# A change to a kernel

A Trainium2 kernel in raw Bass for eight cores. Each change is traced through the code before it is run; then its result is given, and at the end why.

## The inputs

From the reference program:

~~~python
D_MODEL = 1024
BATCH = 32
SEQ = 2048
DEPTH = 1
POOL_WIDTH = D_MODEL // 2
POOL_WINDOWS = (2, 4, 8, 16)
POOL_GROUP = POOL_WIDTH // len(POOL_WINDOWS)
N_HEADS = 8
HEAD_DIM = 64
N_KV_GROUPS = 2
HEADS_PER_GROUP = N_HEADS // N_KV_GROUPS
ATTN_WIDTH = N_HEADS * HEAD_DIM
KV_WIDTH = N_KV_GROUPS * HEAD_DIM
CMP_BLOCK = 32
CMP_STRIDE = 16
CMP_HIDDEN = 256
SEL_BLOCK = 64
N_SELECT = 8
WINDOW = 512
Q_CHUNK = 64
N_BRANCH = 3
IN_WIDTH = POOL_WIDTH + ATTN_WIDTH + 6 * KV_WIDTH + N_BRANCH * N_HEADS + 2 * D_MODEL
N_GROUPS = 4
EXPERTS_PER_GROUP = 8
N_EXPERTS = N_GROUPS * EXPERTS_PER_GROUP
TOP_K_IN_GROUP = 2
EXPERT_FF = 512
EPS = 1e-6
NEG = -1e30
FORCE_SCORE = 1e4
kernel_name = 'hybrid_pool_nsa_hmoe_block'
def setup_inputs(seed: int = 0) -> dict:
    key = jax.random.key(seed)
    ks = jax.random.split(key, 26)
    L, D, f32 = DEPTH, D_MODEL, jnp.float32
    nrm = lambda k, shape: jax.random.normal(k, shape, f32)
    lin = lambda k, shape, fan: nrm(k, shape) * fan ** -0.5
    return {
        'x': nrm(ks[0], (BATCH, SEQ, D)),
        'c': nrm(ks[1], (BATCH, D)),
        'ada_w': 0.5 * lin(ks[2], (L, D, 6 * D), D),
        'ada_b': 0.02 * nrm(ks[3], (L, 6 * D)),
        'norm1_g': 1.0 + 0.02 * nrm(ks[4], (L, D)),
        'w_in': lin(ks[5], (L, D, IN_WIDTH), D),
        'pool_w': lin(ks[6], (L, len(POOL_WINDOWS), POOL_GROUP, POOL_GROUP), POOL_GROUP),
        'pool_scale': 1.0 + 0.1 * nrm(ks[7], (L, POOL_WIDTH)),
        'cmp_pos': 0.02 * nrm(ks[8], (L, 2, CMP_BLOCK, HEAD_DIM)),
        'cmp_w1': lin(ks[9], (L, 2, CMP_BLOCK * HEAD_DIM, CMP_HIDDEN), CMP_BLOCK * HEAD_DIM),
        'cmp_b1': 0.02 * nrm(ks[10], (L, 2, CMP_HIDDEN)),
        'cmp_w2': lin(ks[11], (L, 2, CMP_HIDDEN, HEAD_DIM), CMP_HIDDEN),
        'w_up_pool': lin(ks[12], (L, POOL_WIDTH, D), POOL_WIDTH),
        'w_up_attn': lin(ks[13], (L, ATTN_WIDTH, D), ATTN_WIDTH),
        'w_out': lin(ks[14], (L, D, D), D),
        'norm2_g': 1.0 + 0.02 * nrm(ks[15], (L, D)),
        'router_g_w': lin(ks[16], (L, D, N_GROUPS), D),
        'router_g_b': 0.01 * nrm(ks[17], (L, N_GROUPS)),
        'router_e_w': lin(ks[18], (L, D, N_EXPERTS), D),
        'router_e_b': 0.01 * nrm(ks[19], (L, N_EXPERTS)),
        'exp_w_gate': lin(ks[20], (L, N_EXPERTS, D, EXPERT_FF), D),
        'exp_w_up': lin(ks[21], (L, N_EXPERTS, D, EXPERT_FF), D),
        'exp_w_down': lin(ks[22], (L, N_EXPERTS, EXPERT_FF, D), EXPERT_FF),
        'final_g': 1.0 + 0.02 * nrm(ks[23], (D,)),
    }
~~~

## The kernel

This version passes the check below. Parts that the changes do not touch are left out, as marked.

~~~python
import numpy as np
from contextlib import ExitStack
import concourse.bass as bass
import concourse.mybir as mybir
from concourse.bass_utils import run_bass_kernel_spmd
F32 = mybir.dt.float32
BF16 = mybir.dt.bfloat16
U8 = mybir.dt.uint8
I32 = mybir.dt.int32
U32 = mybir.dt.uint32
AF = mybir.ActivationFunctionType
ALU = mybir.AluOpType
AX = mybir.AxisListType
D = 1024
S = 2048
NCORES = 8
# ... lines 17 to 23 left out
class Prog:
# ... lines 25 to 49 left out
    def emit(self, eng, fn, reads=(), writes=(), sem=None):
        if self.plan:
            return
        is_dma = sem is not None
        if not is_dma:
            sem = 'c_' + eng
            inc = 1
        else:
            self.sem(sem)
            inc = 16
        waits = {}
        def need(dep, raw):
            s, v, e, d = dep
            if (not d) and e == eng and eng == 'pe':
                return
            if d and is_dma and (not raw) and s == sem:
                return
            if self.known[eng].get(s, 0) >= v:
                return
            waits[s] = max(waits.get(s, 0), v)
        for r in reads:
            k = self._key(r)
            if k in self.lastw:
                need(self.lastw[k], True)
        for w in writes:
            k = self._key(w)
            if k in self.lastw:
                need(self.lastw[k], False)
            for dep in self.readers.get(k, {}).values():
                need(dep, False)
        for s, v in waits.items():
            self.known[eng][s] = v
        self.semcount[sem] += inc
        tick = self.semcount[sem]
        me = (sem, tick, eng, is_dma)
        self.ops[eng].append((list(waits.items()), fn, sem, inc))
        for r in reads:
            k = self._key(r)
            self.readers.setdefault(k, {})[(eng, sem)] = me
        for w in writes:
            k = self._key(w)
            self.lastw[k] = me
            self.readers[k] = {}
# ... lines 93 to 95 left out
        for eng in self.ENGS:
# ... lines 97 to 105 left out
    def fence(self, eng, keys):
# ... lines 107 to 109 left out
        for k in keys:
# ... lines 111 to 114 left out
            for s, v, e, d in deps:
                if self.known[eng].get(s, 0) < v:
                    waits[s] = max(waits.get(s, 0), v)
# ... lines 118 to 121 left out
    def run(self):
        nc = self.nc
        P = self
# ... lines 125 to 147 left out
class Ring:
    def __init__(self, P, slots):
        self.P = P
# ... lines 151 to 157 left out
    def get(self, loader):
        i = self.idx
        self.idx += 1
        if self.P.plan:
            self.seq.append(loader)
            return i, self.slots[i % NR]
        self.top_up()
        assert self.loaded > i, ("ring too many live chunks", i)
        return i, self.slots[i % NR]
    def done(self, i):
        if self.P.plan:
            return
        self.dead.add(i)
        self.top_up()
# ... lines 172 to 182 left out
def build(nseq):
    nc = bass.Bass("TRN2", target_bir_lowering=False)
    ntok = nseq * S
    def din(name, shape, dt=F32):
        return nc.dram_tensor(name, list(shape), dt, kind="ExternalInput").ap()
    x_d = din("x", [ntok, D])
    cT_d = din("cT", [128, 8, nseq])
    adaw_d = din("ada_wc", [24, 128, 2048])
    adabT_d = din("adabT", [128, 48])
    adabr_d = din("adab_r", [nseq, 4 * D])
    n2gr_d = din("n2g_r", [nseq, D])
    n1g_d = din("n1g", [128, 8])
    fgbc_d = din("fg_bc", [128, D])
    wch_d = din("wch", [NCH, 128, SLOT])
    poolw_d = din("pool_w_r", [128, 4, 128])
    psc_d = din("pscT", [128, 4])
    posT_d = din("posT", [128, 2, 16])
# ... lines 200 to 205 stand in the diff
    maskD_d = din("maskD", [128, 128])
    maskW_d = din("maskW", [128, 128])
    maskC_d = din("maskC", [128, 16, 128])
    e40_d = din("e40", [64, 2560])
    ptcur_d = din("ptcur", [128, 4, 128])
    ptfirst_d = din("ptfirst", [128, 4, 128])
    ptprev_d = din("ptprev", [128, 4, 128])
    ovl_d = din("ovl1", [128, 33])
    selv_d = din("selvalid", [128, 16, 32])
    selb_d = din("selbias", [128, 16, 32])
    tri_d = din("tri", [128, 128])
    tri32_d = din("tri32", [128, 32, 32])
    ebase_d = din("ebase", [128, 32])
    codes_d = din("codes", [128, 2, ntok // 128])
    thr_d = din("thr", [128, ntok // 128])
    brow_d = din("brow", [128, 2])
    wfirst_d = din("wfirst", [128, 12])
    y_d = nc.dram_tensor("y", [ntok, D], F32, kind="ExternalOutput").ap()
    NT = ntok // 128
    NB = 2 * NT + NEXP - 1
    NS = -(-NB // NL)
    NBR = NL * NS
    assert NBR <= 256
    ROWS = NEXP * NT + 256
    WB = 128 * 24576
    x1_d = nc.dram_tensor("x1s", [ntok, D], F32).ap()
    h2_d = nc.dram_tensor("h2s", [ntok, D], BF16).ap()
    yk_d = nc.dram_tensor("yks", [2 * ntok, D], F32).ap()
    wsc_d = nc.dram_tensor("wsc", [NEXP * WB], U8).ap()
# ... lines 235 to 240 stand in the diff
        def sb(name, shape, dt, stack=es):
            uniq[0] += 1
            return stack.enter_context(nc.sbuf_tensor(f"{name}_u{uniq[0]}", list(shape), dt))
        identb = sb("identb", [128, 128], BF16)
        identf = sb("identf_s", [128, 128], F32)
        wk = sb("wk", [128, NT, 2], F32)
# ... lines 247 to 249 left out
        codes = sb("codes_s", [128, 2, nseq * 16], F32)
        slotu = [sb(f'slotu{i}', [128, 8], U32) for i in range(2)]
        thr = sb("thr", [128, nseq * 16], F32)
        banks = [es.enter_context(nc.psum_tensor(f"bank{i}", [128, 512], F32)) for i in range(6)]
        ACCA = es.enter_context(nc.psum_tensor("ACCA", [128, 512], F32))
        ACCB = es.enter_context(nc.psum_tensor("ACCB", [128, 512], F32))
        R = Ring(P, [])
# ... lines 257 to 259 left out
        def PS():
            b = banks[P.nbank % 6]
# ... lines 262 to 264 left out
        def PSY():
            pools['y'] += 1
            return banks[4 + pools['y'] % 2]
        def PSA():
            pools['a'] += 1
            return banks[pools['a'] % 3]
        def PSD():
            pools['d'] += 1
            return banks[3 + pools['d'] % 3]
        def MM(out, lhsT, rhs, start=True, stop=True, rd=(), wr=()):
            P.emit('pe', lambda e: e.matmul(out, lhsT, rhs, start=start, stop=stop, skip_group_check=True), rd, wr)
        def TR(out, in_, ident, rd=(), wr=()):
            P.emit('pe', lambda e: e.transpose(out, in_, ident), rd, wr)
        def ACT(out, in_, func, rd=(), wr=(), **kw):
            P.emit('act', lambda e: e.activation(out=out, in_=in_, func=func, **kw), rd, wr)
        def ACOPY(out, in_, rd=(), wr=()):
            P.emit('act', lambda e: e.copy(out=out, in_=in_), rd, wr)
# ... lines 282 to 286 left out
        def TT(out, in0, in1, op, rd=(), wr=(), eng='dve'):
            P.emit(eng, lambda e: e.tensor_tensor(out=out, in0=in0, in1=in1, op=op), rd, wr)
        def STT(out, in0, scalar, in1, op0, op1, rd=(), wr=()):
            P.emit('dve', lambda e: e.scalar_tensor_tensor(out=out, in0=in0, scalar=scalar, in1=in1, op0=op0, op1=op1), rd, wr)
        def CP(out, in_, rd=(), wr=(), eng='dve'):
            P.emit(eng, lambda e: e.tensor_copy(out=out, in_=in_), rd, wr)
        def DMA(eng, out, in_, sem, rd=(), wr=()):
            P.emit(eng, lambda e: e.dma_start(out=out, in_=in_), rd, wr, sem=sem)
        def plainchunk(src, n):
            def loader(slot, si):
                DMA('pool', slot[:, 0:n], src[:, 0:n], f'ring{si}', (), [slot])
            return loader
        def wstream(c):
            n = 1120 if c in (2, 11) else 1536 if c >= 15 else 2048
            def loader(slot, si):
                if c not in stored:
                    stored.add(c)
                    DMA('pool', slot[:, 0:n], wch_d[c][:, 0:n], f'ring{si}', (), [slot])
                    DMA('sp', wst_d[c][:, 0:n], slot[:, 0:n], f'wst{si}', [slot], [('wst', c)])
                else:
                    DMA('sp', slot[:, 0:n], wst_d[c][:, 0:n], f'ringh{si}', [('wst', c)], [slot])
            return loader
        def V3(ap2d, a):
            return ap2d.rearrange("p (a b) -> p a b", a=a)
        def phase_a(ph):
            def a(name, shape, dt):
                return sb(name, shape, dt, ph)
# ... lines 314 to 318 left out
            ptprev = a("ptprev_s", [128, 4, 128], BF16)
            selvalid = a("selvalid_s", [128, 16, 32], BF16)
            selbiasc = a("selbias_s", [128, 16, 32], BF16)
            modT = a("modT", [128, 16, nseq], F32)
            s1T = a("s1T", [128, 8, nseq], F32)
            poolw = a("poolw_s", [128, 4, 128], BF16)
# ... lines 325 to 332 stand in the diff
            wfirst = a("wfirst_s", [128, 12], F32)
            g1bc = a("g1bc", [128, D], F32)
            s2bc = a("s2bc", [128, D], F32)
            sh2bc = a("sh2bc", [128, D], F32)
            ksr = [a(f"ksr{g}", [128, 2560], BF16) for g in range(2)]
            kwr = [a(f"kwr{g}", [128, 1536], BF16) for g in range(2)]
# ... lines 339 to 351 left out
            mixT = a("mixT", [128, 8, 512], BF16)
# ... lines 353 to 362 left out
            tmp4 = a('tmp4', [128, 2, 4, 32], F32)
            psc = a('psc', [128, 2, 32], F32)
            score = a('score', [128, 2, 32], F32)
            m8 = a('m8', [128, 2, 8], F32)
            selb = a('selb', [128, 2, 64], BF16)
            den = a('den', [128, 3, 2, 4], F32)
            coef = a('coef', [128, 3, 2, 4], F32)
            oattn = [a('oattn', [128, 512], BF16)] * 2
# ... lines 371 to 377 stand in the diff
            mhalf = a("mhalf", [128, 1], F32)
            rv2 = a("rv2", [128, 4], F32)
            ss2 = a("ss2", [128, 4], F32)
            lgs = [a(f'lg{i}', [128, 4, 36], F32) for i in range(2)]
            sm = a('sm', [128, 8, 4], F32)
            goh = a('goh', [128, 4, 4], F32)
            eg = a('eg', [128, 4, 4], F32)
            lesel = a('lesel', [128, 4, 8], F32)
            t8 = a('t8', [128, 4, 8], F32)
            o8 = a('o8', [128, 2, 4, 8], F32)
# ... lines 388 to 400 stand in the diff
            mrow = [h2t[0:nseq, :], s2bc[0:nseq, :]]
            brw = [x2[i][0:nseq, :] for i in range(2)]
            n2row = g1bc[0:nseq, :]
            def MS(ap, v, t):
                P.emit('dve', lambda e: e.memset(ap, v), (), [t])
# ... lines 406 to 413 left out
                MS(t[:], 1.0, t)
            DMA('pool', cT[:], cT_d, 'l_cT', (), [cT])
            DMA('pool', identb[:], identf_d, 'l_idb', (), [identb])
            for c in range(NR):
                R.warm(c)
# ... lines 419 to 425 stand in the diff
            late = [(posT, posT_d), (ptcur, ptcur_d), (ptfirst, ptfirst_d), (ptprev, ptprev_d), (poolw, poolw_d), (w2sb, w2r_d),
                    (maskD, maskD_d), (maskW, maskW_d), (selvalid, selv_d), (selbiasc, selb_d), (tri, tri_d)]
            for n_, (dst, src) in enumerate(late):
                DMA('pool', dst[:], src, f'lt{n_}', (), [dst])
            for p in range(2):
                for g in range(2):
                    DMA('pool', vcaug[p][:, g, 64:97], ovl_d, f'lo{p}{g}', (), [vcaug[p]])
            for m in range(5):
                o_ = m * 512
                DMA('pool', ksr[0][64:128, o_:o_ + 512], e40_d[:, o_:o_ + 512], f'le0{m}', (), [('ks', 0, m)])
                DMA('pool', ksr[1][0:64, o_:o_ + 512], e40_d[:, o_:o_ + 512], f'le1{m}', (), [('ks', 1, m)])
            def adac(j):
                return plainchunk(adaw_d[j], 2048)
            for j in range(8):
                ci, w = R.get(adac(j))
                wv = V3(w[:, 0:2048], 8)
                bk = PS()
                for fc in range(2):
                    for k in range(8):
                        MM(bk[:, fc * nseq:(fc + 1) * nseq], wv[:, k, fc * 128:(fc + 1) * 128], cT[:, k, :],
                           start=(k == 0), stop=(k == 7), rd=[w, cT], wr=[bk])
                R.done(ci)
                TT(modT[:, 2 * j:2 * j + 2, :], V3(bk[:, 0:2 * nseq], 2),
                   adabT[:, 2 * j:2 * j + 2].unsqueeze(2).broadcast_to([128, 2, nseq]), ALU.add, rd=[bk, adabT], wr=[modT])
# ... lines 450 to 455 stand in the diff
                P.emit('dve', lambda e: e.tensor_copy(out=base[1][:, 4, :], in_=ebase[:]), [ebase], [base[1]])
                MS(fill[:], PAD, fill)
# ... lines 458 to 463 stand in the diff
                    for q in range(4):
                        ci, w = R.get(adac(8 + q4 * 4 + q))
                        wv = V3(w[:, 0:2048], 8)
                        for k in range(8):
                            MM(bk[0:nseq, 0:256], cT[:, k, :], wv[:, k, :], start=(k == 0), stop=(k == 7), rd=[w, cT], wr=[bk])
                        R.done(ci)
                        cs = slice(q * 256, q * 256 + 256)
                        TT(mr[:, cs], bk[0:nseq, 0:256], br[:, cs], ALU.add, rd=[bk, br], wr=[mr])
                        yield 1.0
                    if q4 == 0:
                        TS(mr, mr, 0.5, None, ALU.mult, rd=[mr], wr=[mr])
# ... lines 475 to 481 stand in the diff
                for q in range(2):
                    casts.append((wsc3[e_][:, q * 12288:(q + 1) * 12288].bitcast(BF16), eall_d[e_][:, q * 6144:(q + 1) * 6144]))
            ncast = [0]
            def cast_some(n):
                for _ in range(n):
                    if ncast[0] < len(casts):
                        dst, src = casts[ncast[0]]
                        DMA('pool', dst, src, f'cast{ncast[0] % 6}', (), [('wsc', ncast[0])])
                        ncast[0] += 1
            def WC(c):
                return R.get(wstream(c))
            def mmcost(n):
                return max(n, 64) * 0.00043
            def d1_load(si, i):
                r0 = si * 512 + i * 128
                DMA('sp', xs[i % 2][:], x_d[r0:r0 + 128, :], f'xl{i % 2}', (), [xs[i % 2]])
            def gap(x):
                return ('gap', x)
# ... lines 500 to 508 left out
            def d1n3(si, pr):
                for j in range(2):
                    i = 2 * pr + j
                    TS(xn[j][:], xs[j][:], rv[:, i:i + 1], None, ALU.mult, rd=[xs[j], (rv.name, i)], wr=[xn[j]])
                    if pr == 0:
                        d1_load(si, i + 2)
            def d1(si, pre):
                b, st = divmod(si, 4)
                p = si % 2
# ... lines 518 to 522 left out
                for pr in range(2):
# ... lines 524 to 532 left out
                    for h in range(2):
# ... lines 534 to 538 left out
                        for c in range(4):
                            cc = 4 * h + c
                            o_, i_ = h1T[:, cc, pr * 256:(pr + 1) * 256], tv[h][:, c * 256:(c + 1) * 256]
# ... lines 542 to 579 left out
                for hp in range(2):
                    ca, w = WC(3 + hp)
                    wv = V3(w[:, 0:2048], 8)
# ... lines 583 to 593 left out
                for hp in range(2):
                    ca, w = WC(5 + hp)
                    wv = V3(w[:, 0:2048], 8)
                    for h2 in range(2):
# ... lines 598 to 601 left out
                        if hp == 0:
                            for g in range(2):
                                s_ = V3(bk[64 * g:64 * g + 64, :], 32)
                                ACOPY(KG[h2][0:64, 1:33, g, :], s_, rd=[bk], wr=[KG[h2]])
                                CP(KG[h2][64:128, 0:32, g, :], s_, rd=[bk], wr=[KG[h2]])
                        else:
                            kr, nm, m = (ksr, 'ks', 5) if h2 == 0 else (kwr, 'kw', 3)
                            o_ = (si % m) * 512
# ... lines 610 to 613 left out
                for g in range(4):
                    bk = PSY()
                    gs = slice(g * 128, (g + 1) * 128)
# ... lines 617 to 649 left out
                for kv in range(2):
# ... lines 651 to 655 left out
                    for qd in range(2):
                        ca, w = WC(7 + 2 * kv + qd)
                        wv = V3(w[:, 0:2048], 8)
# ... lines 659 to 681 left out
                    X, Y = xg_[:, :, :, 0:nb], tg_[:, :, :, 0:nb]
# ... lines 683 to 706 left out
            def att(si, ms):
# ... lines 708 to 794 left out
                for i in range(4):
# ... lines 796 to 822 left out
                    def S_(t):
                        br, g, kj, first, last = tasks[t]
# ... lines 825 to 827 left out
                        if br == 'win':
                            o_ = (sj % 3) * 512 + (kj % 4) * 128
                            MM(V3(bk[:, :], 4), kwr[g][:, o_:o_ + 128], rq_(g, i), rd=[('kw', g, sj % 3), (qz[g].name, i)], wr=[bk])
                        else:
                            o_ = (sj % 5) * 512 + (kj % 4) * 128
                            MM(V3(bk[:, :], 4), ksr[g][:, o_:o_ + 128], rq_(g, i), rd=[('ks', g, sj % 5), (qz[g].name, i)], wr=[bk])
                    def E_(t):
                        br, g, kj, first, last = tasks[t]
# ... lines 836 to 842 left out
                    def V_(t):
                        br, g, kj, first, last = tasks[t]
# ... lines 845 to 850 left out
                        for hh in range(4):
                            MM(accb[:, hh * 65:(hh + 1) * 65], pt[:, hh * 128:(hh + 1) * 128], va,
                               start=(first and hh == 0), stop=last, rd=[pt, key], wr=[accb])
                        if last:
                            dst = owin if br == 'win' else osel
                            ACOPY(dst[:, g].rearrange("p a b -> p (a b)"), accb[:, 0:260], rd=[accb], wr=[dst])
# ... lines 857 to 880 left out
            def d2_pre(si):
                for i in range(2):
                    r0 = si * 512 + i * 128
                    DMA('sp', x2[i % 2][:], x_d[r0:r0 + 128, :], f'x2l{i % 2}', (), [x2[i % 2]])
            def gates(si, nxt):
                b, st = divmod(si, 4)
                p = si % 2
                h1T = h1Ts[p]
                hk = [(h1T.name, 0), (h1T.name, 1)]
# ... lines 890 to 895 stand in the diff
                ns = 0
                for side in range(2):
                    srcT = ypl[p] if side == 0 else oaT[p]
                    sk_ = [(srcT.name, g) for g in range(4)] if side == 0 else [srcT]
                    for dc in range(8):
                        cm, wm = WC(15 + side * 8 + dc)
                        bkg = PSD()
                        for k in range(8):
                            MM(bkg[:, :], wm[:, k * 128:(k + 1) * 128], h1T[:, k, :], start=(k == 0), stop=(k == 7), rd=[wm] + hk, wr=[bkg])
                            yield mmcost(512)
                        sg_ = sigh[:, ns % 2, :]
                        sk = ('sig', ns % 2)
# ... lines 908 to 912 left out
                        for kc in range(4):
                            MM(bka[:, :], wm[:, 1024 + kc * 128:1152 + kc * 128], srcT[:, kc, :], start=(kc == 0), stop=(kc == 3),
                               rd=[wm] + sk_, wr=[bka])
                            yield mmcost(512)
                        if side == 0:
                            STT(mixT[:, dc, :], sg_, 1.0, bka[:, :], ALU.add, ALU.mult, rd=[sk, bka], wr=[mixT])
                        else:
                            STT(sg_, sg_, 1.0, bka[:, :], ALU.add, ALU.mult, rd=[sk, bka], wr=[sk])
                            TT(mixT[:, dc, :], sg_, mixT[:, dc, :], ALU.add, rd=[sk, mixT], wr=[mixT])
                        R.done(cm)
                    if side == 0:
                        d2_pre(si)
            def outpost(si, last):
# ... lines 926 to 946 stand in the diff
                    hb = hbs[i % 2]
                    ACT(hb[:], t[:], AF.Square, rd=[t], wr=[hb, (ss2.name, i)], accum_out=ss2[:, i:i + 1])
                    yield gap(1.0)
                    TS(rv2[:, i:i + 1], ss2[:, i:i + 1], 1.0 / D, EPS, ALU.mult, ALU.add, rd=[(ss2.name, i)], wr=[(rv2.name, i)])
                    TT(rv2[:, i:i + 1], rv2[:, i:i + 1], mhalf[:], ALU.pow, rd=[(rv2.name, i), mhalf], wr=[(rv2.name, i)], eng='pool')
                    yield gap(1.0)
# ... lines 953 to 985 stand in the diff
                def red(out, in_, op, rd, wr):
                    P.emit('dve', lambda e: e.tensor_reduce(out=out, in_=in_, axis=AX.X, op=op), rd, wr)
                def b3(ap2, n):
                    return ap2.unsqueeze(2).broadcast_to([128, 4, n])
                def wf(a0, n):
                    return wfirst[:, a0:a0 + n].unsqueeze(1).broadcast_to([128, 4, n])
                L4 = lg[:, :, 0:4]
                gmax, gsum, gp_, mm, m0, m1, ed, w0 = [sm[:, q, :] for q in range(8)]
                red(gmax, L4, ALU.max, [lg], [sm])
                TT(eg[:], L4, b3(gmax, 4), ALU.subtract, rd=[lg, sm], wr=[eg])
                TT(goh[:], L4, b3(gmax, 4), ALU.is_equal, rd=[lg, sm], wr=[goh])
                ACT(eg[:], eg[:], AF.Exp, rd=[eg], wr=[eg])
                yield 1
                TT(goh[:], goh[:], wf(8, 4), ALU.mult, rd=[goh, wfirst], wr=[goh])
                red(mm, goh[:], ALU.max, [goh], [sm])
                TT(goh[:], goh[:], b3(mm, 4), ALU.is_equal, rd=[goh, sm], wr=[goh])
                yield 1
                red(gsum, eg[:], ALU.add, [eg], [sm])
                P.emit('dve', lambda e: e.reciprocal(out=gp_, in_=gsum), [sm], [sm])
                TT(lesel[:], lg[:, :, 4:12], b3(goh[:, :, 0], 8), ALU.mult, rd=[lg, goh], wr=[lesel])
                yield 1
                for g in range(1, 4):
                    TT(t8[:], lg[:, :, 4 + 8 * g:12 + 8 * g], b3(goh[:, :, g], 8), ALU.mult, rd=[lg, goh], wr=[t8])
                    TT(lesel[:], lesel[:], t8[:], ALU.add, rd=[lesel, t8], wr=[lesel])
                    yield 1
                for k, mk in enumerate([m0, m1]):
                    red(mk, lesel[:], ALU.max, [lesel], [sm])
                    TT(t8[:], lesel[:], b3(mk, 8), ALU.is_equal, rd=[lesel, sm], wr=[t8])
                    TT(t8[:], t8[:], wf(0, 8), ALU.mult, rd=[t8, wfirst], wr=[t8])
                    yield 1
                    red(mm, t8[:], ALU.max, [t8], [sm])
                    TT(o8[:, k], t8[:], b3(mm, 8), ALU.is_equal, rd=[t8, sm], wr=[o8])
                    if k == 0:
                        STT(lesel[:], o8[:, 0], -1e30, lesel[:], ALU.mult, ALU.add, rd=[o8, lesel], wr=[lesel])
                    yield 1
                TT(ed, m1, m0, ALU.subtract, rd=[sm], wr=[sm])
# ... lines 1022 to 1024 left out
                P.emit('dve', lambda e: e.reciprocal(out=w0, in_=w0), [sm], [sm])
                TT(w0, w0, gp_, ALU.mult, rd=[sm], wr=[sm])
                yield 1
                j0 = gst * 4
                CP(wk[:, j0:j0 + 4, 0], w0, rd=[sm], wr=[wk])
                TT(wk[:, j0:j0 + 4, 1], ed, w0, ALU.mult, rd=[sm], wr=[wk])
                yield 1
                for k in range(2):
                    TT(OH[:, k].rearrange("p t (g e) -> p t g e", g=4), goh[:].unsqueeze(3).broadcast_to([128, 4, 4, 8]),
                       o8[:, k].unsqueeze(2).broadcast_to([128, 4, 4, 8]), ALU.mult, rd=[goh, o8], wr=[OH])
                TT(Ab[:], OH[:, 0], OH[:, 1], ALU.add, rd=[OH], wr=[Ab])
# ... lines 1036 to 1038 left out
                MM(bk[:, 0:128], tri[:], Ab[:].rearrange("p t e -> p (t e)"), rd=[tri, Ab], wr=[bk])
                MM(bk[:, 128:256], onesb[:], Ab[:].rearrange("p t e -> p (t e)"), rd=[onesb, Ab], wr=[bk])
                bs, bp = base[gst % 2], base[(gst + 1) % 2]
                CP(bs[:, 0, :], bp[:, 4, :], rd=[bp], wr=[bs])
                for t in range(4):
                    TT(bs[:, t + 1, :], bs[:, t, :], bk[:, 128 + 32 * t:160 + 32 * t], ALU.add, rd=[bs, bk], wr=[bs])
# ... lines 1045 to 1052 stand in the diff
                yield 1
                yield 1
                idflat = idt_d.rearrange("r (c o) -> (r c) o", o=1)
                for k in range(2):
                    for i in range(4):
                        P.emit('pool', lambda e, k=k, i=i: e.indirect_dma_start(
                            out=idflat, out_offset=bass.IndirectOffsetOnAxis(ap=su[:, k * 4 + i:k * 4 + i + 1], axis=0),
                            in_=codes[:, k, j0 + i:j0 + i + 1], in_offset=None),
                            [su, codes] + ([('idt', 'fill', f) for f in range(ROWS // 128)] if gst == 0 else []),
                            [('idt', gst, k, i)], sem=f'sc{gst % 2}')
# ... lines 1063 to 1065 left out
            def par(key, gs):
                tot = [totals.get((key, n)) for n in range(len(gs))]
                if None in tot:
                    for n, g in enumerate(gs):
# ... lines 1070 to 1075 left out
                acc_ = [0.0] * len(gs)
                live = [True] * len(gs)
                while any(live):
                    fr = [acc_[n] / max(tot[n], 1e-9) if live[n] else 2.0 for n in range(len(gs))]
                    n = fr.index(min(fr))
                    try:
                        c = next(gs[n])
# ... lines 1083 to 1087 left out
            def chain(gs):
# ... lines 1089 to 1125 left out
        def phase_b(ph):
# ... lines 1127 to 1145 left out
            NXG = 6
            xg = [sb(f"xg{i}", [128, D], BF16, ph) for i in range(NXG)]
            xT = [sb(f"xT{i}", [128, 8, 128], BF16, ph) for i in range(2)]
# ... lines 1149 to 1154 left out
            def red(out, in_, op, rd, wr):
                P.emit('dve', lambda e: e.tensor_reduce(out=out, in_=in_, axis=AX.X, op=op), rd, wr)
            last = base[(4 * nseq - 1) % 2]
# ... lines 1158 to 1208 left out
            def wload(n, after=()):
                l, s_ = order[n]
                b_ = l * NS + s_
# ... lines 1212 to 1217 left out
                P.emit('sp', go, [eoff] + list(after), [wl[l]], sem=f'wl{l}')
            def gather(n):
                l, s_ = order[n]
                b_ = l * NS + s_
                t = xg[n % NXG]
                P.emit('pool', lambda e: e.indirect_dma_start(
                    out=t[:], out_offset=None, in_=h2_d,
                    in_offset=bass.IndirectOffsetOnAxis(ap=gidu[:, b_:b_ + 1], axis=0),
                    bounds_check=bound(e, ntok - 1), oob_is_err=False), [gidu], [t], sem=f'xg{n % NXG}')
            def stage_t(n):
                t, x_ = xg[n % NXG], xT[n % 2]
# ... lines 1229 to 1233 left out
            def stage_gu(n):
                l, s_ = order[n]
                w, x_ = wl[l], xT[n % 2]
# ... lines 1237 to 1248 left out
            def stage_d(n):
                l, s_ = order[n]
                b_ = l * NS + s_
# ... lines 1252 to 1272 left out
            for n in range(NBR):
# ... lines 1274 to 1278 left out
                if n > 0:
                    stage_d(n - 1)
                    l, s_ = order[n - 1]
# ... lines 1282 to 1285 left out
            def cb(t, q):
                j = t % NCB
                o_ = (j % 2) * 6144 + q * 2048
# ... lines 1289 to 1304 left out
            def cloady(t):
                r0 = t * 128
                for k in range(2):
                    DMA('sp', cb(t, 1 + k), yk_d[k * ntok + r0:k * ntok + r0 + 128, :], f'cy{k}_{t % NCB}', YK, [(f'c{k}', t % NCB)])
            def cmain(t):
                i = t % NCB
                b = t // 16
                x_, y0, y1 = cb(t, 0), cb(t, 1), cb(t, 2)
# ... lines 1313 to 1315 left out
            def cmid(t):
                i = t % NCB
                x_, y0 = cb(t, 0), cb(t, 1)
# ... lines 1319 to 1322 left out
            def cfin(t):
                i = t % NCB
                x_ = cb(t, 0)
# ... lines 1326 to 1351 left out
        P.plan = True
        gen()
        R.seq = []
        gen()
        P.plan = False
# ... lines 1357 to 1359 left out
def _consts():
# ... lines 1361 to 1409 left out
    t32 = (np.arange(32)[:, None] > np.arange(32)[None, :]).astype(f)
# ... lines 1411 to 1420 left out
def _chunks(wp, inp):
# ... lines 1422 to 1431 left out
    w1 = np.asarray(inp['cmp_w1'][0], f)
    for kv in range(2):
        t = np.transpose(w1[kv].reshape(2, 16, 64, 256), (0, 2, 1, 3)).reshape(128, 16, 256)
        for qd in range(2):
            put(7 + 2 * kv + qd, t[:, 8 * qd:8 * qd + 8].reshape(128, 2048))
    for side in range(2):
        up = np.asarray(inp['w_up_pool' if side == 0 else 'w_up_attn'][0], f)
# ... lines 1439 to 1441 left out
    wo = np.asarray(inp['w_out'][0], f)
    for dh in range(2):
        for kh in range(2):
            put(31 + dh * 2 + kh, _rows(wo[kh * 512:(kh + 1) * 512, dh * 512:(dh + 1) * 512], 4))
    return ch
def prep_shared(inp):
    f = np.float32
    m = dict(_consts())
    m['ada_wc'] = _cols(np.asarray(inp['ada_w'][0], f), 24)
    adab = np.asarray(inp['ada_b'][0], f)
    m['adabT'] = _fm(adab, 48)
    m['n1g'] = _fm(inp['norm1_g'][0], 8)
    m['fg_bc'] = np.ascontiguousarray(np.broadcast_to(np.asarray(inp['final_g'], f)[None], (128, D)), f)
    w_in = np.asarray(inp['w_in'][0], f)
    qperm = np.array([512 + (g * 4 + hh) * 64 + d for hh in range(4) for g in range(2) for d in range(64)])
# ... lines 1457 to 1462 stand in the diff
    pos = np.asarray(inp['cmp_pos'][0], f)
    m['posT'] = np.ascontiguousarray(np.transpose(pos.reshape(2, 2, 16, 64), (1, 3, 0, 2)).reshape(128, 2, 16))
    b1 = np.asarray(inp['cmp_b1'][0], f)
    m['b1T'] = np.ascontiguousarray(np.transpose(b1.reshape(2, 2, 128), (2, 0, 1)))
    w2 = np.asarray(inp['cmp_w2'][0], f)
    m['w2r'] = np.ascontiguousarray(np.transpose(w2.reshape(2, 2, 128, 64), (2, 0, 1, 3)))
    rwf = np.concatenate([np.asarray(inp['router_g_w'][0], f), np.asarray(inp['router_e_w'][0], f)], 1)
    m['rw'] = np.ascontiguousarray(np.transpose(rwf.reshape(8, 128, 36), (1, 0, 2)))
    rb = np.concatenate([np.asarray(inp['router_g_b'][0], f), np.asarray(inp['router_e_b'][0], f)], 0)
    m['rb_bc'] = np.ascontiguousarray(np.broadcast_to(rb[None], (128, 36)), f)
    ea = np.zeros((NEXP, 128, 12288), f)
    ea[:, :, 0:4096] = np.transpose(np.asarray(inp['exp_w_gate'][0], f).reshape(NEXP, 8, 128, 512), (0, 2, 1, 3)).reshape(NEXP, 128, 4096)
    ea[:, :, 4096:8192] = np.transpose(np.asarray(inp['exp_w_up'][0], f).reshape(NEXP, 8, 128, 512), (0, 2, 1, 3)).reshape(NEXP, 128, 4096)
    ea[:, :, 8192:12288] = np.transpose(np.asarray(inp['exp_w_down'][0], f).reshape(NEXP, 4, 128, 1024), (0, 2, 1, 3)).reshape(NEXP, 128, 4096)
    m['exp_all'] = ea
    return m
def prep_core(inp, shared, b0, nseq):
# ... lines 1480 to 1485 stand in the diff
    ntok = nseq * S
    m['adab_r'] = np.ascontiguousarray(np.broadcast_to(np.asarray(inp['ada_b'][0][2048:6144], f)[None], (nseq, 4 * D)))
    m['n2g_r'] = np.ascontiguousarray(np.broadcast_to(np.asarray(inp['norm2_g'][0], f)[None], (nseq, D)))
    m['ebase'] = np.ascontiguousarray(np.broadcast_to(np.arange(NEXP) * ntok, (128, NEXP)), f)
    tok = (np.arange(ntok // 128)[None, :] * 128 + np.arange(128)[:, None])
    m['thr'] = np.ascontiguousarray(np.broadcast_to(np.arange(ntok // 128) * 128 + 0.5, (128, ntok // 128)), f)
    m['codes'] = np.ascontiguousarray(np.stack([tok, tok + ntok], 1), f)
    return m
_NC_CACHE = {}
def kernel(**inputs):
    nseq = 32 // NCORES
    if nseq not in _NC_CACHE:
        _NC_CACHE[nseq] = build(nseq)
    nc = _NC_CACHE[nseq]
    shared = prep_shared(inputs)
    in_maps = [prep_core(inputs, shared, core * nseq, nseq) for core in range(NCORES)]
    res = run_bass_kernel_spmd(nc, in_maps, core_ids=list(range(NCORES)))
    out = np.concatenate([np.asarray(r["y"], np.float32).reshape(nseq, S, D) for r in res.results], axis=0)
    return out
~~~

## The check

Each version is built for the chip and then run in the instruction-level simulator with its race detector on. The run must end, and the outputs must be finite and agree with the reference within bounds. A version can fail by a data race, a semaphore race, a deadlock, NaN or inf, wrong values, a read of memory that it has not written, or a refusal by the build. The simulator fills memory that was never written with NaN and refuses most reads of bytes that still belong to an earlier tile.

## Change 1, to the kernel above

~~~diff
--- before.py
+++ after.py
@@ -200,6 +200,8 @@
     b1T_d = din("b1T", [128, 2, 2])
     w2r_d = din("w2r", [128, 2, 2, 64])
     rw_d = din("rw", [128, 8, 36])
+    xT_d = din("xT", [ntok // 128, 128, 1024])
+    wot_d = din("wo_t", [8, 128, 1024])
     rbbc_d = din("rb_bc", [128, 36])
     eall_d = din("exp_all", [NEXP, 128, 12288])
     identf_d = din("identf", [128, 128])
@@ -235,6 +237,9 @@
     idt_d = nc.dram_tensor("idt", [ROWS, 128], F32).ap()
     wst_d = nc.dram_tensor("wst", [NCH, 128, SLOT], BF16).ap()
     mod_d = nc.dram_tensor("mods", [nseq, 4 * D], F32).ap()
+    G_d = nc.dram_tensor("gs", [nseq, 128, 288], F32).ap()
+    W2_d = nc.dram_tensor("w2s", [nseq, 128, 8, 108], BF16).ap()
+    cc_d = nc.dram_tensor("ccs", [nseq, 36], F32).ap()
     with ExitStack() as es:
         P = Prog(nc, es)
         uniq = [0]
@@ -325,8 +330,9 @@
             pscT = a("pscT_s", [128, 4], F32)
             biasc = a("biasc", [128, 2, 2], F32)
             w2sb = a("w2sb", [128, 2, 2, 64], BF16)
-            rw = a("rw_s", [128, 8, 36], F32)
-            rb_bc = a("rb_bc_s", [128, 36], F32)
+            G = a("G", [128, 8, 36], F32)
+            W2 = a("W2", [128, 8, 108], BF16)
+            cbc = a("cbc", [128, 36], F32)
             cT = a("cT_s", [128, 8, nseq], BF16)
             tri = a("tri_s", [128, 128], BF16)
             onesb = a("onesb", [128, 128], BF16)
@@ -371,7 +377,7 @@
             hbs = [a(f"hb{i}", [128, D], BF16) for i in range(2)]
             wores = [a(f"wores{i}", [128, 2048], BF16) for i in range(4)]
             sigh = a('sigh', [128, 2, 512], F32)
-            h2f = sigh[:].rearrange("p a b -> p (a b)").rearrange("p (a b) -> p a b", a=8)
+            xT = sigh[:].rearrange("p a b -> p (a b)").rearrange("p (a b) -> p a b", a=8)
             tmp = a('tmp', [128, 512], F32)
             x2 = [a(f"x2{i}", [128, D], F32) for i in range(2)]
             h2t = a("h2t", [128, D], F32)
@@ -388,13 +394,12 @@
             OH = a('OH', [128, 2, 4, 32], F32)
             Ab = a('Ab', [128, 4, 32], BF16)
             rk = a('rk', [128, 4, 32], F32)
-            t32 = a('t32', [128, 4, 32], F32)
             slotf = a('slotf', [128, 2, 4], F32)
             NSUP = 4 * nseq
             ring = [a(f"ring{i}", [128, SLOT], BF16) for i in range(NR)]
             R.slots = ring
-            adabT = a("adabT_s", [128, 48], F32)
-            n1g = a("n1g_s", [128, 8], F32)
+            adabT = tmp[:, 208:256]
+            n1g = tmp[:, 200:208]
             posT = a("posT_s", [128, 2, 16], BF16)
             b1T = a("b1T_s", [128, 2, 2], F32)
             fill = tmp[:, 0:128]
@@ -419,7 +424,7 @@
             for q in range(2):
                 DMA('sp', xs[q][:], x_d[q * 128:q * 128 + 128, :], f'xl{q}', (), [xs[q]])
             for (dst, src) in [(adabT, adabT_d), (n1g, n1g_d), (b1T, b1T_d), (n2row, n2gr_d), (identf, identf_d), (pscT, psc_d),
-                               (rw, rw_d), (rb_bc, rbbc_d), (codes, codes_d), (thr, thr_d), (wfirst, wfirst_d),
+                               (codes, codes_d), (thr, thr_d), (wfirst, wfirst_d),
                                (ebase, ebase_d), (brow, brow_d)]:
                 DMA('sp', dst[:], src, 'cst_sp', (), [dst])
             P.barrier(skip=[f'ring{i}' for i in range(NR)] + ['xl0', 'xl1'])
@@ -450,6 +455,10 @@
             TS(s1T[:], modT[:, 8:16, :], 1.0, None, ALU.add, rd=[modT], wr=[s1T])
             TT(s1T[:], s1T[:], n1g[:].unsqueeze(2).broadcast_to([128, 8, nseq]), ALU.mult, rd=[s1T, n1g], wr=[s1T])
             TS(w2sb[:], w2sb[:], 0.5, None, ALU.mult, rd=[w2sb], wr=[w2sb])
+            def wotc(kc):
+                def loader(slot, si):
+                    DMA('sp', slot[:, :].bitcast(F32), wot_d[kc], f'ringh{si}', (), [slot])
+                return loader
             def modgen():
                 for q in range(4):
                     DMA('pool', wores[q][:], wch_d[31 + q][:, 0:2048], f'lw{q}', (), [wores[q]])
@@ -458,6 +467,18 @@
                 for f in range(ROWS // 128):
                     DMA('sp', idt_d[f * 128:(f + 1) * 128, :], fill[:], 'fill', [fill], [('idt', 'fill', f)])
                 bk = banks[3]
+                hf = hbs[0][:].bitcast(F32)
+                rwt = V3(hf[:, 0:288], 8)
+                rbt = hf[:, 288:324]
+                mT = hf[:, 324:324 + 24 * nseq].rearrange("p (q c s) -> p q c s", q=3, c=8)
+                mf = mixT[:].rearrange("p a b -> p (a b)").bitcast(F32)
+                N2 = 36 * nseq
+                GG = mf[:, 0:8 * N2].rearrange("p (c s e) -> p c s e", c=8, s=nseq)
+                w2f = mf[:, 8 * N2:9 * N2].rearrange("p (s e) -> p s e", s=nseq)
+                g_t = hbs[1][:, 0:576].bitcast(F32)
+                w2t = hbs[1][:, 0:108 * nseq].rearrange("p (s j e) -> p s j e", s=nseq, j=3)
+                DMA('sp', rwt, rw_d, 'l_rw', (), [hbs[0]])
+                DMA('sp', rbt, rbbc_d, 'l_rb', (), [hbs[0]])
                 for q4 in range(4):
                     mr, br = mrow[q4 % 2], brw[q4 % 2]
                     DMA('sp', br, adabr_d[:, q4 * D:(q4 + 1) * D], f'brwl{q4 % 2}', (), [br])
@@ -475,7 +496,36 @@
                     if q4 == 2:
                         TS(mr, mr, 1.0, None, ALU.add, rd=[mr], wr=[mr])
                         TT(mr, mr, n2row, ALU.mult, rd=[mr, n2row], wr=[mr])
+                    if q4 < 3:
+                        for c in range(8):
+                            TR(bk[:, c * nseq:(c + 1) * nseq], mr[:, c * 128:(c + 1) * 128], identf[0:nseq, 0:nseq], rd=[mr], wr=[bk])
+                        CP(mT[:, q4], V3(bk[:, 0:8 * nseq], 8), rd=[bk], wr=[hbs[0]])
                     DMA('sp', mod_d[:, q4 * D:(q4 + 1) * D], mr, f'modst{q4 % 2}', [mr], [('mod_d', q4)])
+                for c in range(8):
+                    MM(bk[0:nseq, 0:36], mT[:, 1, c, :], rwt[:, c, :], start=(c == 0), stop=(c == 7), rd=[hbs[0]], wr=[bk])
+                TT(tmp[0:nseq, 128:164], bk[0:nseq, 0:36], rbt[0:nseq, :], ALU.add, rd=[bk, hbs[0]], wr=['ctmp'])
+                DMA('sp', cc_d, tmp[0:nseq, 128:164], 'ccst', ['ctmp'], ['cc_d'])
+                yield 0.5
+                for s_ in range(nseq):
+                    TT(V3(g_t, 8), rwt, mT[:, 2, :, s_:s_ + 1].broadcast_to([128, 8, 36]), ALU.mult, rd=[hbs[0]], wr=[hbs[1]])
+                    DMA('sp', G_d[s_], g_t, 'gst', [hbs[1]], [('G_d', s_)])
+                    TT(GG[:, :, s_, :], V3(g_t, 8), mT[:, 0, :, s_:s_ + 1].broadcast_to([128, 8, 36]), ALU.mult, rd=[hbs[0], hbs[1]], wr=[mixT])
+                    yield 0.5
+                for kc in range(8):
+                    ci, w = R.get(wotc(kc))
+                    wv = V3(w[:, :].bitcast(F32), 8)
+                    for c in range(8):
+                        MM(bk[:, 0:N2], wv[:, c, :], GG[:, c].rearrange("p s e -> p (s e)"), start=(c == 0), stop=(c == 7), rd=[w, mixT], wr=[bk])
+                        yield 0.5
+                    R.done(ci)
+                    p3 = V3(bk[:, 0:N2], nseq)
+                    CP(w2t[:, :, 0, :], p3, rd=[bk], wr=[hbs[1]])
+                    TT(w2f, p3, w2t[:, :, 0, :], ALU.subtract, rd=[bk, hbs[1]], wr=[mixT])
+                    CP(w2t[:, :, 1, :], w2f, rd=[mixT], wr=[hbs[1]])
+                    TT(w2f, w2f, w2t[:, :, 1, :], ALU.subtract, rd=[mixT, hbs[1]], wr=[mixT])
+                    CP(w2t[:, :, 2, :], w2f, rd=[mixT], wr=[hbs[1]])
+                    DMA('sp', W2_d[:, :, kc, :].rearrange("s p e -> p s e"), w2t.rearrange("p s j e -> p s (j e)"), 'w2st', [hbs[1]], [('W2_d', kc)])
+                    yield 0.5
             MODK = [('mod_d', q) for q in range(4)]
             casts = []
             for e_ in range(NEXP):
@@ -890,6 +940,9 @@
                 if st == 0:
                     for (dst, i4, nm) in [(g1bc, 0, 'g1l'), (sh2bc, 1, 'sh2l'), (s2bc, 2, 's2l')]:
                         DMA('sp', dst[:], mod_d[b:b + 1, i4 * D:(i4 + 1) * D].broadcast_to([128, D]), nm, MODK, [dst])
+                    DMA('sp', G[:].rearrange("p a b -> p (a b)"), G_d[b], 'Gl', [('G_d', b)], [G])
+                    DMA('sp', W2[:], W2_d[b], 'W2l', [('W2_d', q) for q in range(8)], [W2])
+                    DMA('sp', cbc[:], cc_d[b:b + 1, :].broadcast_to([128, 36]), 'cbl', ['cc_d'], [cbc])
                 if nxt is not None:
                     for q in range(2):
                         d1_load(nxt, q)
@@ -926,21 +979,38 @@
                 p = si % 2
                 lg = lgs[p]
                 xb = banks[3]
+                uc = [0]
+                def unit():
+                    uc[0] += 1
+                    return banks[3 + uc[0] % 3] if last else xb
+                def xload(i):
+                    DMA('sp', xT.rearrange("p a b -> p (a b)"), xT_d[si * 4 + i], 'xTl', (), [('sig', 0), ('sig', 1)])
                 def oX(i):
                     t = x2[i % 2]
                     r0 = (si * 4 + i) * 128
-                    for dh in range(2):
-                        ob = banks[4 + dh] if last else xb
+                    for u in range(2):
+                        ob = unit()
                         for k in range(8):
-                            w = wores[dh * 2 + k // 4]
+                            w = wores[u * 2 + k // 4]
                             MM(ob[:, :], mixT[:, k, i * 128:(i + 1) * 128], w[:, (k % 4) * 512:(k % 4 + 1) * 512], start=(k == 0), stop=(k == 7),
                                rd=[mixT, w], wr=[ob])
                             yield mmcost(512)
-                        TT(tmp[:], ob[:, :], g1bc[:, dh * 512:(dh + 1) * 512], ALU.mult, rd=[ob, g1bc], wr=[tmp])
-                        x_ = t[:, dh * 512:(dh + 1) * 512]
-                        TT(x_, x_, tmp[:], ALU.add, rd=[tmp, t], wr=[t])
-                        yield gap(1.2)
+                        cs = slice(u * 512, (u + 1) * 512)
+                        TT(tmp[:], ob[:, :], g1bc[:, cs], ALU.mult, rd=[ob, g1bc], wr=[tmp])
+                        TT(t[:, cs], t[:, cs], tmp[:], ALU.add, rd=[tmp, t], wr=[t])
+                        yield gap(1.0)
+                    ob = unit()
+                    for c in range(8):
+                        MM(ob[:, 0:36], xT[:, c, :], G[:, c, :], start=(c == 0), stop=(c == 7), rd=[('sig', c // 4), G], wr=[ob])
+                        yield 0.25
+                    for k in range(8):
+                        MM(ob[:, 36:144], mixT[:, k, i * 128:(i + 1) * 128], W2[:, k, :], start=(k == 0), stop=(k == 7), rd=[mixT, W2], wr=[ob])
+                        yield 0.1
+                    P.emit('dve', lambda e: e.tensor_reduce(out=lg[:, i, :], in_=ob[:, 0:144].rearrange("p (a e) -> p e a", a=4), axis=AX.X, op=ALU.add),
+                           [ob], [lg])
                     DMA('sp', x1_d[r0:r0 + 128, :], t[:], f'x1s{i % 2}', [t], [('x1', i % 2)])
+                    if i + 1 < 4:
+                        xload(i + 1)
                 def oN(i):
                     t = x2[i % 2]
                     r0 = (si * 4 + i) * 128
@@ -953,33 +1023,15 @@
                     STT(h2t[:], t[:], rv2[:, i:i + 1], s2bc[:], ALU.mult, ALU.mult, rd=[t, (rv2.name, i), s2bc], wr=[h2t])
                     if i + 2 < 4:
                         DMA('sp', t[:], x_d[r0 + 256:r0 + 384, :], f'x2l{i % 2}', (), [t])
-                    TT(h2t[:], h2t[:], sh2bc[:], ALU.add, rd=[h2t, sh2bc], wr=[h2t], eng='dve' if last else 'pool')
-                    yield gap(1.0)
-                def oT(i):
-                    r0 = (si * 4 + i) * 128
-                    hb = hbs[i % 2]
-                    for h in range(2):
-                        for c in range(4):
-                            TR(xb[:, c * 128:(c + 1) * 128], h2t[:, (4 * h + c) * 128:(4 * h + c + 1) * 128], identf[:], rd=[h2t], wr=[xb])
-                            yield 0.25
-                        fo = h2f[:, 4 * h:4 * h + 4, :].rearrange("p a b -> p (a b)")
-                        CP(fo, xb[:, :], rd=[xb], wr=[('sig', h)])
-                        if h == 0:
-                            ACOPY(hb[:], h2t[:], rd=[h2t], wr=[hb])
-                            DMA('sp', h2_d[r0:r0 + 128, :], hb[:], f'h2s{i % 2}', [hb], [('h2', i % 2)])
-                        yield gap(1.5)
-                    for c in range(8):
-                        MM(xb[:, 0:36], h2f[:, c, :], rw[:, c, :], start=(c == 0), stop=(c == 7), rd=[('sig', c // 4), rw], wr=[xb])
-                        yield 0.4
-                    TT(lg[:, i, :], xb[:, 0:36], rb_bc[:], ALU.add, rd=[xb, rb_bc], wr=[lg])
-                    yield gap(0.6)
+                    STT(lg[:, i, :], lg[:, i, :], rv2[:, i:i + 1], cbc[:], ALU.mult, ALU.add, rd=[lg, (rv2.name, i), cbc], wr=[lg])
+                    TT(hb[:], h2t[:], sh2bc[:], ALU.add, rd=[h2t, sh2bc], wr=[hb], eng='dve' if last else 'pool')
+                    DMA('sp', h2_d[r0:r0 + 128, :], hb[:], f'h2s{i % 2}', [hb], [('h2', i % 2)])
+                    yield gap(0.5)
+                xload(0)
                 yield gap(2.0)
-                yield from oX(0)
                 for i in range(4):
+                    yield from oX(i)
                     yield from oN(i)
-                    if i + 1 < 4:
-                        yield from oX(i + 1)
-                    yield from oT(i)
             def misc(si):
                 gst = si
                 lg = lgs[si % 2]
@@ -1045,8 +1097,8 @@
                 TT(rk[:], V3(bk[:, 0:128], 4), bs[:, 0:4, :], ALU.add, rd=[bk, bs], wr=[rk])
                 yield 1
                 for k in range(2):
-                    TT(t32[:], OH[:, k], rk[:], ALU.mult, rd=[OH, rk], wr=[t32])
-                    red(slotf[:, k, :], t32[:], ALU.add, [t32], [slotf])
+                    TT(tmp4[:, 0], OH[:, k], rk[:], ALU.mult, rd=[OH, rk], wr=[tmp4])
+                    red(slotf[:, k, :], tmp4[:, 0], ALU.add, [tmp4], [slotf])
                 su = slotu[gst % 2]
                 CP(su[:], slotf[:].rearrange("p k t -> p (k t)"), rd=[slotf], wr=[su])
                 yield 1
@@ -1457,6 +1509,8 @@
     cols = np.concatenate([np.arange(0, 512), np.arange(1408, 1536), np.arange(1664, 1792), np.arange(1792, 1816),
                            qperm, np.arange(1024, 1152), np.arange(1152, 1280), np.arange(1280, 1408),
                            np.arange(1536, 1664), np.arange(1816, 3864)])
+    wo = np.asarray(inp['w_out'][0], f)
+    m['wo_t'] = np.ascontiguousarray(np.transpose(wo.reshape(8, 128, 8, 128), (0, 3, 2, 1)).reshape(8, 128, 1024))
     m['wch'] = _chunks(w_in[:, cols], inp)
     m['pool_w_r'] = np.ascontiguousarray(np.transpose(np.asarray(inp['pool_w'][0], f), (1, 0, 2)))
     m['pscT'] = _fm(inp['pool_scale'][0], 4)
@@ -1480,6 +1534,7 @@
     f = np.float32
     m = dict(shared)
     m['x'] = np.ascontiguousarray(np.asarray(inp['x'][b0:b0 + nseq], f).reshape(nseq * S, D))
+    m['xT'] = np.ascontiguousarray(np.transpose(m['x'].reshape(-1, 128, 8, 128), (0, 3, 2, 1)).reshape(-1, 128, 1024))
     c = np.asarray(inp['c'][b0:b0 + nseq], f)
     ck = np.transpose(c.reshape(nseq, 8, 128), (2, 1, 0))
     m['cT'] = np.ascontiguousarray(ck)
~~~

### Trace

**Step 1. Hunks in order.**
- Inputs `xT_d`, `wot_d`; DRAM scratch `G_d`, `W2_d`, `cc_d`.
- `rw`, `rb_bc` give way to `G`, `W2`, `cbc`; `h2f` is renamed `xT` (view of `sigh`); `t32` is removed.
- `adabT`, `n1g` become views `tmp[:, 208:256]`, `tmp[:, 200:208]`; two `cst_sp` loads go.
- `wotc` loads fp32 through a ring slot on `ringh{si}`.
- `modgen`: views of `hbs[0]`, `hbs[1]`, `mixT`; transposes and matmuls into `banks[3]`; stores on `ccst`, `gst`, `w2st`; key `'ctmp'`.
- `gates`: loads of `G`, `W2`, `cbc`.
- `outpost`: `unit()`, `xload` on `xTl`, router matmuls in `oX`, `oT` removed, `hb` written by `TT`.
- `misc` uses `tmp4[:, 0]`. Host adds `wo_t`, `xT`.

**Step 2. Do the views overlap?** `nseq` = 4, `N2` = 144. `hf` has 512 floats: `rwt` 0:288, `rbt` 288:324, `mT` 324:420. `mf` has 2048 floats: `GG` 0:1152, `w2f` 1152:1296. In `tmp`: `fill` 0:128, `ctmp` 128:164, `n1g` 200:208, `adabT` 208:256, all disjoint. `g_t` (bf16 0:576) and `w2t` (0:432) do overlap, both under key `hbs[1]`; the first `CP(w2t...)` waits on the `gst` readers. `wotc` writes 1024 floats, which needs `SLOT` = 2048; its definition is left out.

**Step 3. Space.** Added per partition: `W2` 1728 bytes; `G` and `cbc` equal `rw` and `rb_bc`. Removed: 512 + 192 + 32 = 736. Net growth is 992 bytes; the total cannot be formed.

**Step 4. Operands.** The transposes take fp32 `mr` on partitions 0:4 and write [128, 4] fp32. `MM(bk[0:nseq, 0:36], mT..., rwt...)`, the `wv`/`GG` pair and `xT`/`G` are fp32 on both sides; `mixT`/`W2` is bf16 on both. Each new DVE instruction has at most one PSUM tensor input, and its SBUF inputs start at partition 0. The pool `TT(hb[:], h2t[:], sh2bc[:])` is SBUF only. `wotc` on `sp` is fp32 to fp32, so no cast. Nothing illegal turns up.

**Step 5. Two groups in one bank.** Columns 0:36 finish (c = 7) before `start=(k == 0)` on 36:144. The Trainium skill, PSUM — Partial Sum Buffer, states that the first matmul clears written-bits over the bank but not data. The first group adds nothing afterwards, so its values survive. The reduce reads 0:144, all written. `unit()` in the last supertile yields banks 4, 5, 3 for every `i`, each keyed by `ob`.

**Step 6. Arithmetic.** Logits = rv2·(x1·s2)@rw + sh2@rw + rb, with x1 = x + g1·(mix@wo). `mT[:, 0]`, `[:, 1]`, `[:, 2]` are g1 (halved, as in `g1bc`), sh2, s2. `G` = s2·rw and `GG` = g1·G. `wo_t[kc][p, c, j]` = wo[kc·128+j, c·128+p], so the matmul contracts over d and gives rows kc·128+j of wo@GG. `xT[t][p, c, j]` = x[t·128+j, c·128+p]. The three bf16 parts sum back in the reduce. The formula agrees.

**Step 7. Shared semaphores in `modgen`.** `gst`: trip s rewrites `g_t` only after waiting `gst` ≥ 16·s, so one store is in flight at a time; values 16, 32, 48, 64. `w2st` runs 16 to 128 in the same way through `hbs[1]`. `l_rw` and `l_rb` both write key `hbs[0]` on different semaphores, so the second waits on the first, and the first `CP(mT[:, q4], ...)`, ahead of all readers, waits on `l_rb`. `wotc` shares `ringh{si}` with later loads of the slot, separated by the PE readers. These close.

**Step 8. `xload` against `sigh`.** It writes both `('sig', h)` keys; c = 0..3 read `('sig', 0)`, floats 0:512. `xload(i + 1)` waits on the PE readers. `gates` uses the same keys. Ordered.

**Step 9. `tmp4` in `misc`.** Both uses name the tensor `tmp4`; write and `red` have no `yield` between them. Its use in `att` is left out.

**Step 10. `ctmp` bytes against `oX`.** `DMA('sp', cc_d, tmp[0:nseq, 128:164], 'ccst', ['ctmp'], ['cc_d'])` reads under `'ctmp'`, while `TT(tmp[:], ob..., wr=[tmp])` writes under `tmp`. Is there another path? The `cbc` load waits `ccst` ≥ 16 on `sp`, but DVE waits on `cbc` only in `oN(0)`, after the first `tmp` write. On `sp`, `d2_pre` issues the `x2l0` load after that wait, yet DVE reads `t` one instruction after writing `tmp`. That write does wait on `ob`, whose matmuls read `mixT`. `gates` built `mixT` from chunks `WC(15..30)`; in supertile 0 these load on `pool`, not `sp`. `g1l` is issued before the `cbc` load, but it waits on `MODK` only. No edge found yet.

**Step 11. Step 10 missed a route.** `g1l` is issued in `gates`, on `sp`, without a wait on `ccst`. `xload(0)` is emitted after the `cbc` load, but only the router matmuls wait on `xTl`, and these follow both `tmp` writes. One route runs through the ring: the `wst` stores are on `sp`, `DMA('sp', wst_d[c]..., f'wst{si}', [slot], ...)`. A store emitted after the `cbc` load issues after the `ccst` wait; a later `pool` load of that slot waits on it; PE waits on that load. `gates` consumes 16 chunks after the `cbc` load, so if `NR` is well below 16 a slot is stored and refilled inside it. PE then writes `bka`, DVE waits, and the `tmp` write follows. `NR` is left out; this closes for any small ring.

**Step 12. `adabT`, `n1g` and `fill`.** The barrier follows their loads. Their readers are DVE, as are the printed `tmp` writers, and `oX` lies many waited instructions later. `MS(fill[:], PAD, fill)` is a DVE write following the DVE reads of `adabT`, on other columns. Whether `_key` merges views by tensor name is left out; merging only adds waits.

**Step 13. `modgen` against other streams.** It now borrows `hbs` and `mixT` for many yields. `gates` writes `mixT` under key `mixT`, and emits reads of `('W2_d', q)`, which need `modgen` to be fully emitted first, as `MODK` already needs most of it. If `d1` or `att` use `hbs` (for example as `xn`) while `modgen` is interleaved, `rwt` and `mT` would be overwritten in order, giving wrong values. The definition of `xn` and the driver lines 1089 to 1125 are left out. The eight extra `R.get` calls hold one slot at a time and pass through the plan runs.

**Step 14. Waits lost with `oT`.** `h2s` stores keep their keys: `ACT(hb...)` waits on the earlier store, the `TT` waits on `ACT`, the store waits on the `TT`. `h2t` is rewritten by DVE after waiting on its pool reader. `lg[:, i]` is reduced in `oX(i)` and scaled in `oN(i)`, both keyed `lg`. The reload of `t` waits on `x1s` and the compute readers. With i = 2, `x2[0]` was reloaded in `oN(0)`. The new transposes omit `identf` from `rd`; the barrier covers its load.

**Step 15. Weighing.** No printed line gives a certain fault. The riskiest new access is the `ccst` read of `tmp[0:4, 128:164]` under a private key, closed by the wait on `'cc_d'` in the `cbc` load, carried through the ring to `mixT`. Possible but unshown: a race on `tmp` from a use in omitted code, reuse of `hbs` during `modgen`, or space. The forecast is a pass.

Verdict before the run: it passes the check (chance of passing: 62 in 100).

### Result

The version passed the check. It also gave the right result on a Trainium2 chip.

## Why change 1 passed

A near version failed with a data race:

~~~text
PsumBankConflict: PSUM bank conflict (core 0): DVE READ(bank3) and the earlier PE WRITE(bank3) both use PSUM bank 3, partitions 0-31, and nothing orders them: the earlier instruction is PE instruction #1628 and engine DVE is only synchronized with PE instructions through #1616.
Prior Instruction I-2006 :  PE Matmult out=[dt.float32@bank3_set:[[512, 128], [1, 256]]] in=[dt.bfloat16@wores3_u412_set+1536:[[2048, 128], [1, 256]], dt.bfloat16@mixT_u380_set+3584:[[4096, 128], [1, 128]]] start_tensor_calc=False stop_tensor_calc=True tile_size=(128, 128) tile_position=(0, 0)  update:S[c_pe]++1
[cut]
~~~

From that version to this one:

~~~diff
--- before.py
+++ after.py
@@ -982,11 +982,6 @@
                 uc = [0]
                 def unit():
-                    u = uc[0]
                     uc[0] += 1
-                    if last:
-                        b_ = banks[4 + u % 2]
-                        return b_[:, 0:256], [b_], [b_]
-                    h = u % 2
-                    return xb[:, h * 256:(h + 1) * 256], [('xb', h)] + ([xb] if u < 2 else []), [('xb', h), xb]
+                    return banks[3 + uc[0] % 3] if last else xb
                 def xload(i):
                     DMA('sp', xT.rearrange("p a b -> p (a b)"), xT_d[si * 4 + i], 'xTl', (), [('sig', 0), ('sig', 1)])
@@ -994,26 +989,24 @@
                     t = x2[i % 2]
                     r0 = (si * 4 + i) * 128
-                    for u in range(4):
-                        ob, wk_, rk_ = unit()
+                    for u in range(2):
+                        ob = unit()
                         for k in range(8):
-                            w = wores[(u // 2) * 2 + k // 4]
-                            o_ = (k % 4) * 512 + (u % 2) * 256
-                            MM(ob, mixT[:, k, i * 128:(i + 1) * 128], w[:, o_:o_ + 256], start=(k == 0), stop=(k == 7),
-                               rd=[mixT, w], wr=wk_)
-                            yield mmcost(256)
-                        cs = slice(u * 256, (u + 1) * 256)
-                        tm = tmp[:, (u % 2) * 256:(u % 2 + 1) * 256]
-                        TT(tm, ob, g1bc[:, cs], ALU.mult, rd=rk_ + [g1bc], wr=[tmp])
-                        TT(t[:, cs], t[:, cs], tm, ALU.add, rd=[tmp, t], wr=[t])
-                        yield gap(0.2)
-                    ob, wk_, rk_ = unit()
+                            w = wores[u * 2 + k // 4]
+                            MM(ob[:, :], mixT[:, k, i * 128:(i + 1) * 128], w[:, (k % 4) * 512:(k % 4 + 1) * 512], start=(k == 0), stop=(k == 7),
+                               rd=[mixT, w], wr=[ob])
+                            yield mmcost(512)
+                        cs = slice(u * 512, (u + 1) * 512)
+                        TT(tmp[:], ob[:, :], g1bc[:, cs], ALU.mult, rd=[ob, g1bc], wr=[tmp])
+                        TT(t[:, cs], t[:, cs], tmp[:], ALU.add, rd=[tmp, t], wr=[t])
+                        yield gap(1.0)
+                    ob = unit()
                     for c in range(8):
-                        MM(ob[:, 0:36], xT[:, c, :], G[:, c, :], start=(c == 0), stop=(c == 7), rd=[('sig', c // 4), G], wr=wk_)
+                        MM(ob[:, 0:36], xT[:, c, :], G[:, c, :], start=(c == 0), stop=(c == 7), rd=[('sig', c // 4), G], wr=[ob])
                         yield 0.25
                     for k in range(8):
-                        MM(ob[:, 36:144], mixT[:, k, i * 128:(i + 1) * 128], W2[:, k, :], start=(k == 0), stop=(k == 7), rd=[mixT, W2], wr=wk_)
+                        MM(ob[:, 36:144], mixT[:, k, i * 128:(i + 1) * 128], W2[:, k, :], start=(k == 0), stop=(k == 7), rd=[mixT, W2], wr=[ob])
                         yield 0.1
                     P.emit('dve', lambda e: e.tensor_reduce(out=lg[:, i, :], in_=ob[:, 0:144].rearrange("p (a e) -> p e a", a=4), axis=AX.X, op=ALU.add),
-                           rk_, [lg])
+                           [ob], [lg])
                     DMA('sp', x1_d[r0:r0 + 128, :], t[:], f'x1s{i % 2}', [t], [('x1', i % 2)])
                     if i + 1 < 4:
~~~

The change holds because every `oX` access to PSUM is keyed by the whole bank. `unit()` returns `banks[3 + uc[0] % 3] if last else xb`, matmuls carry `wr=[ob]`, and DVE reads carry `rd=[ob, g1bc]` or `[ob]`. Outside the last supertile all three units share `banks[3]`. `emit` makes each DVE read wait for the last matmul, and each new group wait for the previous reader.

The rule comes from the Trainium skill, PSUM — Partial Sum Buffer: two engines on one bank and quadrant collide even at different addresses. The message applies the same rule.

The near version split bank 3 into 256-column halves, with write keys `[('xb', h)] + ([xb] if u < 2 else [])`. The matmul named has `wores3` offset 1536 and `mixT` offset 3584 = 7·512, so k = 7, i = 0. Index 3 = `(u // 2) * 2 + k // 4` gives u = 2 or 3, and offset 1536 = 3·512 + 0·256 makes u even, so u = 2, columns 0:256. That group names `('xb', 0)` alone, so it skips the reader of half 1. The DVE read is not printed. It is likely `TT(tm, ob, g1bc[:, cs], ...)` of u = 1 on columns 256:512, synchronized through #1616 while PE had reached #1628. No chip run of the near version is shown.

The trace in hindsight. Step 5 came nearest the deciding line with "each keyed by `ob`", but traced only the last supertile's banks and the written-bits. It never tested PE against DVE on the shared `banks[3]` of the other supertiles, and step 15 ranked the `ccst` read as riskier.

Step 11 closed that read on the unprinted `NR`: the pass shows no race was reported, not that the ring is the route. Steps 2, 3, 9, 12, 13 and 14 rested on left-out lines (`SLOT`, the space total, `att`, `_key`, `xn` and the driver, the barrier body). The result settles their doubts: the space fits, and the borrowed `hbs` and `mixT` give right values.

To carry over. When a change routes several matmul groups and their DVE evacuations through one PSUM bank under hand-kept dependency keys, check that every write and read names the whole bank as its key. Keys per column range let PE write one half while DVE reads the other.
